# Attention loop: the last third of the tiles issued in written order, with the softmax normalisation split off and moved between filler steps

A Trainium2 kernel in Tile, reviewed for correctness before it was run.

## The reference

~~~python
import jax, jax.numpy as jnp
from jax import lax
import numpy as np
D_MODEL = 1024
BATCH = 1
SEQ = 1024
DEPTH = 1
MIX_WIDTH = D_MODEL
POOL_WIDTH = MIX_WIDTH // 2
POOL_WINDOWS = (2, 4, 8, 16)
N_POOL_GROUPS = len(POOL_WINDOWS)
POOL_GROUP = POOL_WIDTH // N_POOL_GROUPS
NA_WIDTH = MIX_WIDTH - POOL_WIDTH
NA_HEAD_DIM = 64
NA_HEADS = NA_WIDTH // NA_HEAD_DIM
GRID_W = 64
WIN_ROWS = 8
WIN_COLS = 16
COL_BLOCK = 16
COL_BAND = 2 * WIN_COLS
N_COL_BLOCKS = GRID_W // COL_BLOCK
D_FF = 4 * D_MODEL
IN_WIDTH = POOL_WIDTH + 3 * NA_WIDTH
EPS = 1e-6
kernel_name = "hybrid_pool_neighbourhood_attn_block"
def rmsnorm(x, g):
    x32 = x.astype(jnp.float32)
    y = x32 * lax.rsqrt(jnp.mean(jnp.square(x32), axis=-1, keepdims=True) + EPS)
    return y.astype(x.dtype) * g
def pool_mixer(u, w_pool, pool_scale):
    B, T, _ = u.shape
    u32 = u.astype(jnp.float32)
    cs = jnp.concatenate([jnp.zeros((B, 1, POOL_WIDTH), jnp.float32),
                          jnp.cumsum(u32, axis=1)], axis=1)
    t = jnp.arange(T)
    outs = []
    for gi, w in enumerate(POOL_WINDOWS):
        sl = slice(gi * POOL_GROUP, (gi + 1) * POOL_GROUP)
        lo = jnp.clip(t - w // 2, 0, T)
        hi = jnp.clip(t - w // 2 + w, 0, T)
        cs_g = cs[:, :, sl]
        win_sum = jnp.take(cs_g, hi, axis=1) - jnp.take(cs_g, lo, axis=1)
        mean = win_sum / (hi - lo).astype(jnp.float32)[None, :, None]
        outs.append(mean - u32[:, :, sl])
    pooled = jnp.stack(outs, axis=2).astype(u.dtype)
    mixed = jnp.einsum('btgc,gcd->btgd', pooled, w_pool)
    return mixed.reshape(B, T, POOL_WIDTH) * pool_scale
def neighbourhood_attention(q, k, v, rpb):
    B, T, H, dh = q.shape
    rows = T // GRID_W
    kr = min(WIN_ROWS, rows)
    scale = dh ** -0.5
    def to_grid(a):
        return a.reshape(B, rows, GRID_W, H, dh).transpose(0, 3, 1, 2, 4)
    q_g, k_g, v_g = to_grid(q), to_grid(k), to_grid(v)
    cols = np.arange(GRID_W)
    c0 = np.clip(cols - WIN_COLS // 2, 0, GRID_W - WIN_COLS)
    band_start = np.clip(np.arange(N_COL_BLOCKS) * COL_BLOCK - WIN_COLS // 2, 0, GRID_W - COL_BAND)
    key_cols = band_start[:, None] + np.arange(COL_BAND)
    q_cols = (np.arange(N_COL_BLOCKS) * COL_BLOCK)[:, None] + np.arange(COL_BLOCK)
    qc0 = c0[q_cols][:, :, None]
    kc = key_cols[:, None, :]
    col_ok = (kc >= qc0) & (kc < qc0 + WIN_COLS)
    dc_idx = np.clip(kc - q_cols[:, :, None] + WIN_COLS - 1, 0, 2 * WIN_COLS - 2)
    bias_c = rpb[:, :, dc_idx]
    col_ok_b = jnp.asarray(col_ok)[:, :, None, :]
    def row_block(r):
        r0 = jnp.clip(r - kr // 2, 0, rows - kr)
        k_rows = lax.dynamic_slice_in_dim(k_g, r0, kr, axis=2)
        v_rows = lax.dynamic_slice_in_dim(v_g, r0, kr, axis=2)
        k_band = jnp.take(k_rows, key_cols, axis=3)
        v_band = jnp.take(v_rows, key_cols, axis=3)
        q_row = lax.dynamic_index_in_dim(q_g, r, axis=2, keepdims=False)
        q_row = q_row.reshape(B, H, N_COL_BLOCKS, COL_BLOCK, dh)
        s = jnp.einsum('bhjqd,bhijkd->bhjqik', q_row, k_band).astype(jnp.float32) * scale
        dr_idx = r0 + jnp.arange(kr) - r + (WIN_ROWS - 1)
        bias = jnp.take(bias_c, dr_idx, axis=1).transpose(0, 2, 3, 1, 4)
        s = s + bias[None].astype(jnp.float32)
        s = jnp.where(col_ok_b, s, -jnp.inf)
        p = jax.nn.softmax(s.reshape(B, H, N_COL_BLOCKS, COL_BLOCK, kr * COL_BAND), axis=-1)
        p = p.reshape(B, H, N_COL_BLOCKS, COL_BLOCK, kr, COL_BAND).astype(v.dtype)
        o = jnp.einsum('bhjqik,bhijkd->bhjqd', p, v_band)
        return o.reshape(B, H, GRID_W, dh)
    out = lax.map(row_block, jnp.arange(rows))
    return out.transpose(1, 0, 3, 2, 4).reshape(B, T, H * dh)
def setup_inputs(seed: int = 0) -> dict:
    key = jax.random.key(seed)
    ks = jax.random.split(key, 12)
    f32 = jnp.float32
    x = jax.random.normal(ks[0], (BATCH, SEQ, D_MODEL), f32)
    norm_mix_g = 1.0 + 0.02 * jax.random.normal(ks[1], (DEPTH, D_MODEL), f32)
    w_in = jax.random.normal(ks[2], (DEPTH, D_MODEL, IN_WIDTH), f32) * D_MODEL ** -0.5
    w_pool = jax.random.normal(ks[3], (DEPTH, N_POOL_GROUPS, POOL_GROUP, POOL_GROUP), f32) * POOL_GROUP ** -0.5
    pool_scale = 1.0 + 0.1 * jax.random.normal(ks[4], (DEPTH, POOL_WIDTH), f32)
    rpb = 0.5 * jax.random.normal(ks[5], (DEPTH, NA_HEADS, 2 * WIN_ROWS - 1, 2 * WIN_COLS - 1), f32)
    w_out = jax.random.normal(ks[6], (DEPTH, MIX_WIDTH, D_MODEL), f32) * MIX_WIDTH ** -0.5
    norm_mlp_g = 1.0 + 0.02 * jax.random.normal(ks[7], (DEPTH, D_MODEL), f32)
    w_up = jax.random.normal(ks[8], (DEPTH, D_MODEL, D_FF), f32) * D_MODEL ** -0.5
    w_down = jax.random.normal(ks[9], (DEPTH, D_FF, D_MODEL), f32) * D_FF ** -0.5
    final_g = 1.0 + 0.02 * jax.random.normal(ks[10], (D_MODEL,), f32)
    return {"x": x, "norm_mix_g": norm_mix_g, "w_in": w_in, "w_pool": w_pool,
            "pool_scale": pool_scale, "rpb": rpb, "w_out": w_out,
            "norm_mlp_g": norm_mlp_g, "w_up": w_up, "w_down": w_down,
            "final_g": final_g}
def reference(x, norm_mix_g, w_in, w_pool, pool_scale, rpb, w_out,
              norm_mlp_g, w_up, w_down, final_g):
    B, T, _ = x.shape
    for l in range(DEPTH):
        h = rmsnorm(x, norm_mix_g[l])
        proj = h @ w_in[l]
        u = proj[..., :POOL_WIDTH]
        q, k, v = jnp.split(proj[..., POOL_WIDTH:], 3, axis=-1)
        q = q.reshape(B, T, NA_HEADS, NA_HEAD_DIM)
        k = k.reshape(B, T, NA_HEADS, NA_HEAD_DIM)
        v = v.reshape(B, T, NA_HEADS, NA_HEAD_DIM)
        a = pool_mixer(u, w_pool[l], pool_scale[l])
        b = neighbourhood_attention(q, k, v, rpb[l])
        x = x + jnp.concatenate([a, b], axis=-1) @ w_out[l]
        h = rmsnorm(x, norm_mlp_g[l])
        x = x + jnp.square(jax.nn.relu(h @ w_up[l])) @ w_down[l]
    return rmsnorm(x, final_g)
_drawn_inputs = setup_inputs
def setup_inputs(seed=0):
    import zlib
    import numpy as np
    out = dict(_drawn_inputs(seed))
    spreads = {}
    factors = {'norm_mix_g': 4.407, 'norm_mlp_g': 3.445, 'final_g': 2.916}
    for name, (base, spread) in spreads.items():
        noise = np.random.default_rng([zlib.crc32(name.encode()), seed]).standard_normal(out[name].shape)
        drawn = base * np.exp(spread * noise) if base else spread * noise
        out[name] = __import__('jax').numpy.asarray(drawn.astype(out[name].dtype))
    for name, factor in factors.items():
        out[name] = (out[name] * factor).astype(out[name].dtype)
    return out
~~~

## The kernel before

This version passed the check below.

Parts that the change does not touch are left out, as marked.

~~~python
from contextlib import ExitStack
import concourse.bass as bass
import concourse.tile as tile
from concourse import mybir
from concourse.masks import make_identity
from concourse._compat import with_exitstack
F32 = mybir.dt.float32
F32R = mybir.dt.float32r
AF = mybir.ActivationFunctionType
ALU = mybir.AluOpType
PSUM = bass.MemoryType.PSUM
DRAM = bass.MemoryType.DRAM
P = 128
T = 1024
D = 1024
DFF = 4096
NC8 = 8
HALF = 512
WINDOWS = (2, 4, 8, 16)
GW = 64
EPS = 1e-6
BIG = 1e30
BANDS = ((0, 24, 0), (8, 32, 1), (24, 32, 1), (40, 24, 2))
WIDTHS = (24, 32, 24)
WOFF = (0, 24, 56)
WSUM = 80
KR = 12
NPAIR = 16
NARROW, WIDE = 13, 3
EARLY = 4
LOADS, CUTS, STAGGERED = 10, 4, 4
@with_exitstack
def block_kernel(ctx, tc, x, norm_mix_g, w_in, w_pool, pool_scale, rpb, w_out,
# ... lines 34 to 43 left out
    pad0 = ctx.enter_context(tc.tile_pool(name="pad0", bufs=1))
    pad0.tile([P, 88], F32, name="padding0")
    const = ctx.enter_context(tc.tile_pool(name="const", bufs=1))
    dram = ctx.enter_context(tc.tile_pool(name="dram", bufs=1, space=DRAM))
    banks = [tc.tile_pool(name="psum", bufs=2, space=PSUM), tc.tile_pool(name="psum2", bufs=8, space=PSUM, reuse_waits="tile")]
    firstp = ExitStack()
    psum = [firstp.enter_context(banks[0])]
    small = ctx.enter_context(tc.tile_pool(name="small", bufs=4))
    pad1 = ctx.enter_context(tc.tile_pool(name="pad1", bufs=1))
    pad1.tile([P, 80], F32, name="padding1")
    ka = ctx.enter_context(tc.tile_pool(name="ka", bufs=2, side="right", reuse_waits="tile"))
    k2 = ctx.enter_context(tc.tile_pool(name="k2", bufs=5, side="right"))
    first = ExitStack()
    kb = first.enter_context(tc.tile_pool(name="kb", bufs=2, side="right"))
    k4 = first.enter_context(tc.tile_pool(name="k4", bufs=1, side="right"))
    def bank(tag):
        return psum[0].tile([P, 512], F32, tag=tag, name=f"ps_{tag}")
    def t2(name, dt=F32):
        return k2.tile([P, 512], dt, tag="k2", name=name)
    def t4(name, dt=F32):
        return k4.tile([P, 1024], dt, tag="k4", name=name, bufs=NARROW)
    def t4w(name, n=1040):
        return k4.tile([P, 1152], F32, tag="k4w", name=name, bufs=WIDE)[:, :n]
    def t16(pool, name):
        return pool.tile([P, 4096], F32R, tag="k16", name=name)
    def r32(ap):
        return ap.bitcast(F32)
    ident = const.tile([P, P], F32, name="ident")
    make_identity(nc, ident)
    mhalf = const.tile([P, 1], F32, name="mhalf")
    nc.gpsimd.memset(mhalf, -0.5)
    psc = const.tile([P, 4], F32, name="psc")
    ef = const.tile([P, 4, 16], F32, name="ef")
# ... lines 77 to 84 left out
    def rstd(ssq):
        ms = small.tile([P, 1], F32, tag="ms", name="ms")
        if len(ssq) == 2:
            nc.gpsimd.tensor_scalar(out=ms, in0=ssq[0], scalar1=ssq[1], scalar2=EPS,
                                    op0=ALU.add, op1=ALU.add)
        else:
            nc.gpsimd.tensor_scalar(out=ms, in0=ssq[0], scalar1=EPS, scalar2=None, op0=ALU.add)
        rs = small.tile([P, 1], F32, tag="rs", name="rs")
        nc.gpsimd.tensor_tensor(out=rs, in0=ms, in1=mhalf, op=ALU.pow)
        return rs
    def sumsq(src, scratch):
        ssq = small.tile([P, 1], F32, tag="ssq", name="ssq")
        nc.scalar.activation(out=scratch, in_=src, func=AF.Square, scale=D ** -0.5, accum_out=ssq)
        return ssq
    def normed(src, gs, hn):
        n = D // len(gs)
        cuts = [slice(k * n, (k + 1) * n) for k in range(len(gs))]
        rs = rstd([sumsq(src[:, c], hn[:, c]) for c in cuts])
        for c, g in zip(cuts, gs):
# ... lines 104 to 132 left out
    vd = dram.tile([T, HALF], F32, name="vd")
    ad = dram.tile([T, D], F32, name="ad")
    di = dram.tile([8, 5, 16, KR, WSUM], F32, name="di")
    df = dram.tile([8, 8, 16, 8, WSUM], F32, name="df")
    x2 = dram.tile([T, D], F32, name="x2")
    us = [dram.tile([NPAIR, P, HALF], F32, name=f"us{i}") for i in range(7)]
# ... lines 139 to 150 left out
    with ExitStack() as pv:
        vp = pv.enter_context(tc.tile_pool(name="vp", bufs=1))
        hp_ = pv.enter_context(tc.tile_pool(name="hn", bufs=2))
        wvh = vp.tile([P, NC8, HALF], F32R, name="wvh")
        wvl = vp.tile([P, NC8, HALF], F32R, name="wvl")
        gb = vp.tile([P, D], F32, name="gb")
        ones = vp.tile([1, P], F32, name="ones")
        grow = vp.tile([1, D], F32, name="grow")
# ... lines 159 to 166 left out
        tb = pv.enter_context(tc.tile_pool(name="tb", bufs=1))
        p0 = tb.tile([8, 15, 72], F32, name="p0")
        strip = tb.tile([P, 15, 32], F32, name="strip")
# ... lines 170 to 188 left out
        def norm_x(tt):
            hn = hp_.tile([P, D], F32, tag="hn", name="hn")
# ... lines 191 to 210 left out
        tf = tb.tile([P, 15, WSUM], F32, name="tf")
        ti = tb.tile([P, 16, WSUM], F32, name="ti")
# ... lines 213 to 233 left out
        def store_tables():
            for s in range(4, 9):
                nc.sync.dma_start(out=di[:, s - 4].rearrange("h b r c -> b h (r c)"),
                                  in_=ti[:, 8 - s:8 - s + KR, :])
            for a in (0, 1, 2, 3, 5, 6, 7):
                nc.sync.dma_start(out=df[:, a].rearrange("h b r c -> b h (r c)"),
# ... lines 240 to 260 left out
            if tt + 2 < NC8:
                hn = norm_x(tt + 2)
            project_v(tt)
            if tt == 3:
                build_tables()
            if tt == 3:
                weights.append(fetch(cols.pop(0)))
            if tt == 5:
                pieces(*weights[0], 2, nc.gpsimd)
                flush()
            if tt == 5:
                store_tables()
    def project(w, pss, chunks=range(NC8), blocked=False):
        for th, ps in pss:
            sl = slice(th * HALF, (th + 1) * HALF)
            for c in chunks:
                g, k = divmod(c, 4)
                ah, al = hh[g][:, k, sl], hl[g][:, k, sl]
                if blocked:
                    ah = ah.rearrange("p (r j c) -> p j r c", r=8, j=4)
                    al = al.rearrange("p (r j c) -> p j r c", r=8, j=4)
                yield from three(ps, w[0][:, c, :], w[1][:, c, :], ah, al, c == 0, c == NC8 - 1)
    mixed = {}
    def pool_group(g, loaded):
        w = WINDOWS[g]
        wgt = loaded()
        u = t4w("u")
        nc.gpsimd.memset(u[:, 0:8], 0.0)
        nc.gpsimd.memset(u[:, 1032:1040], 0.0)
        for th in range(2):
            ps = bank("pp")
            yield from project(wgt, [(th, ps)])
            nc.scalar.copy(out=u[:, 8 + th * HALF:8 + (th + 1) * HALF], in_=ps)
        wg = k2.tile([P, 512], F32, tag="k2", name="wr")[:, :P]
        nc.sync.dma_start(out=wg, in_=w_pool[g])
        wgs = k2.tile([P, 512], F32R, tag="k2", name="wgs")
        plh, pll = [], []
        sums = [u, t4w("ps0")]
        def first():
            nc.vector.tensor_tensor(out=sums[1][:, 1:1040], in0=u[:, 0:1039], in1=u[:, 1:1040], op=ALU.add)
        def double(k, lo, hi):
            s, d = sums[-1], t4w("ps1")
            nc.vector.tensor_tensor(out=d[:, lo:hi], in0=s[:, lo - k:hi - k], in1=s[:, lo + k:hi + k], op=ALU.add)
            sums.append(d)
        def mean():
            s = sums[-1]
            nl, nr = w // 2, w // 2 - 1
            nc.vector.tensor_tensor(out=s[:, 8:8 + nl], in0=s[:, 8:8 + nl], in1=ef[:, g, 0:nl], op=ALU.mult)
            if nr:
                nc.vector.tensor_tensor(out=s[:, 1032 - nr:1032], in0=s[:, 1032 - nr:1032],
                                        in1=ef[:, g, 8:8 + nr], op=ALU.mult)
            nc.vector.scalar_tensor_tensor(out=u[:, 8:1032], in0=s[:, 8:1032], scalar=1.0 / w,
                                           in1=u[:, 8:1032], op0=ALU.mult, op1=ALU.subtract)
        def weights_split():
            split(wgs[:, :P], wgs[:, P:2 * P], wg)
        def parts(k):
            if k == 0:
                plh.append(t4("plh", F32R))
                pll.append(t4("pll", F32R))
            sl = slice(k * HALF, (k + 1) * HALF)
            split(plh[0][:, sl], pll[0][:, sl], u[:, 8 + k * HALF:8 + (k + 1) * HALF])
        chain = [first]
        k, lo, hi = 1, 1, 1040
        while 2 * k < w:
            lo, hi = lo + k, hi - k
            chain.append(lambda k=k, lo=lo, hi=hi: double(k, lo, hi))
            k *= 2
        later.extend(chain + [mean, weights_split, lambda: parts(0), lambda: parts(1)])
        def last():
            mixed[g] = t4("mx")
            for th in range(2):
                sl = slice(th * HALF, (th + 1) * HALF)
                ps = bank("pp")
                yield from three(ps, wgs[:, :P], wgs[:, P:2 * P], plh[0][:, sl], pll[0][:, sl], True, True)
                nc.scalar.activation(out=mixed[g][:, sl], in_=ps, func=AF.Copy, scale=psc[:, g:g + 1])
        return last
    with ExitStack() as pt_:
        bp = pt_.enter_context(tc.tile_pool(name="bp", bufs=1))
        qk = pt_.enter_context(tc.tile_pool(name="qk", bufs=12))
        sp = pt_.enter_context(tc.tile_pool(name="sp", bufs=4))
        bias = {}
        for e in range(2):
            for rb in range(2):
                bt = bp.tile([P, KR, WSUM], F32, name=f"bias{e}{rb}")
                nc.gpsimd.memset(bt, BIG)
                bias[e, rb] = bt
        def load_bias(h, e, rb):
            bt = bias[e, rb]
            if rb == 0:
                nc.sync.dma_start(out=bt[64:128], in_=di[h, 0:4].rearrange("s b r c -> (s b) r c"))
                nc.sync.dma_start(out=bt[0:64, 0:8, :], in_=df[h, 0:4].rearrange("s b r c -> (s b) r c"))
            else:
                nc.sync.dma_start(out=bt[0:80], in_=di[h].rearrange("s b r c -> (s b) r c"))
                nc.sync.dma_start(out=bt[80:128, 4:12, :], in_=df[h, 5:8].rearrange("s b r c -> (s b) r c"))
        def load_v(hp, j):
            c0, w, _ = BANDS[j]
            raw = t2("vraw").rearrange("p (c n) -> p c n", c=4)
            for c in range(4):
                src = bass.AP(vd.tensor, vd.offset + (c * 4 * GW + c0) * HALF + hp * P,
                              [[GW * HALF, 4], [HALF, w], [1, P]])
                nc.sync.dma_start(out=raw[:4 * w, c, :], in_=src)
            return raw
        def split_v(raw, j):
            w = BANDS[j][1]
            vhl = t4("vhl", F32R).rearrange("p (c s d) -> p c s d", c=4, s=4)
            split(vhl[:4 * w, :, 0:4:3, :], vhl[:4 * w, :, 1:3, :],
                  raw[:4 * w].rearrange("p c (e d) -> p c e d", e=2), lo_eng=nc.gpsimd)
            return vhl
        def tq(name):
            return qk.tile([P, T], F32R, tag="qk", name=name)
        def side(e):
            return slice(64 * e, 64 * e + 64), slice(64 - 64 * e, 128 - 64 * e)
        ready = {}
        def project_qk(hp, loaded, last_first=False):
            kl = [tq("kl") for _ in range(2)]
            q1 = [tq("q1") for _ in range(2)]
            k1 = [tq("k1") for _ in range(2)]
            ready[hp] = q1, k1, kl
            wgt = loaded()
            for th in range(2):
                ps = bank("pp")
                yield from project(wgt, [(th, ps)], blocked=True)
                for e in range(2):
                    me, ot = side(e)
                    psj = ps[me].rearrange("p (j n) -> p j n", j=4)
                    q5 = q1[e].rearrange("p (j b n) -> p j b n", j=4, b=2)
                    nc.scalar.mul(out=q5[me, :, th], in_=psj, mul=-0.125)
                    nc.vector.scalar_tensor_tensor(
                        out=q5[ot, :, th], in0=psj, scalar=-0.125,
                        in1=r32(q5[me, :, th]), op0=ALU.mult, op1=ALU.subtract)
            def evac(th, ps):
                sl = slice(th * HALF, (th + 1) * HALF)
                for e in range(2):
                    me, ot = side(e)
                    nc.scalar.copy(out=k1[e][me, sl], in_=ps[me])
                    nc.vector.tensor_tensor(out=kl[e][me, sl], in0=ps[me],
                                            in1=r32(k1[e][me, sl]), op=ALU.subtract)
                    nc.sync.dma_start(out=r32(k1[e][ot, sl]), in_=r32(k1[e][me, sl]))
                    nc.sync.dma_start(out=r32(kl[e][ot, sl]), in_=r32(kl[e][me, sl]))
            wgt = loaded()
            if last_first:
                pss = [(th, bank("pp")) for th in range(2)]
                yield from project(wgt, pss, range(4))
                yield from project(wgt, pss, range(4, NC8))
                for th, ps in pss:
                    evac(th, ps)
            else:
                for th in range(2):
                    ps = bank("pp")
                    yield from project(wgt, [(th, ps)])
                    evac(th, ps)
        tiles = [(hp, j, e, rb) for hp in range(4) for j in range(4) for e in range(2) for rb in range(2)]
        bs, vraw, vhls, state = [], {}, {}, {}
        def scores(i):
            hp, j, e, rb = tiles[i]
            q1, k1, kl = ready[hp]
            c0, w, jt = BANDS[j]
            n = KR * w
            ks = (slice(4 * rb, 4 * rb + KR), slice(c0, c0 + w))
            qt = q1[e][:, (2 * j + rb) * P:(2 * j + rb + 1) * P]
            ps = bank("S")
            nc.tensor.matmul(ps[:, :n], qt, k1[e].rearrange("p (r c) -> p r c", c=GW)[:, ks[0], ks[1]],
                             start=True, stop=False)
            nc.tensor.matmul(ps[:, :n], qt, kl[e].rearrange("p (r c) -> p r c", c=GW)[:, ks[0], ks[1]],
                             start=False, stop=True)
            s = sp.tile([P, 384], F32, tag="s", name="s")
            mn = small.tile([P, 1], F32, tag="mn", name="mn")
            nc.vector.tensor_tensor_reduce(
                out=s[:, :n].rearrange("p (r c) -> p r c", c=w),
                in0=ps[:, :n].rearrange("p (r c) -> p r c", c=w),
                in1=bias[e, rb][:, :, WOFF[jt]:WOFF[jt] + w],
                scale=1.0, scalar=3e38, op0=ALU.add, op1=ALU.min, accum_out=mn)
            if j == 3 and hp < 3:
                load_bias(2 * hp + 2 + e, e, rb)
            return s, mn
        def softmax(i, s, mn):
            n = KR * BANDS[tiles[i][1]][1]
            sm = small.tile([P, 1], F32, tag="sm", name="sm")
            nc.scalar.activation(out=s[:, :n], in_=s[:, :n], func=AF.Exp,
                                 bias=mn, scale=-1.0, accum_out=sm)
            ri = small.tile([P, 1], F32, tag="ri", name="ri")
            nc.vector.reciprocal(out=ri, in_=sm)
            nc.gpsimd.tensor_scalar(out=s[:, :n], in0=s[:, :n], scalar1=ri,
                                    scalar2=1.0, op0=ALU.mult, op1=ALU.mult)
        def turned(i, s):
            w = BANDS[tiles[i][1]][1]
            pt = bank("T")
            for c in range(3):
                nc.tensor.transpose(pt[:4 * w, c * P:(c + 1) * P], s[:, c * 4 * w:(c + 1) * 4 * w], ident)
            pth = sp.tile([P, 3, 2, P], F32R, tag="pth", name="pth", bufs=2)
            split(pth[:4 * w, :, 0, :], pth[:4 * w, :, 1, :],
                  pt[:4 * w, :3 * P].rearrange("p (c q) -> p c q", c=3))
            return pth
        def values(i, pth):
            hp, j, e, rb = tiles[i]
            w = BANDS[j][1]
            if rb == 0:
                state["po"] = bank("O")
            po = state["po"]
            for c in range(3):
                nc.tensor.matmul(po[:, 256 * rb:256 * rb + 256],
                                 vhls[hp, j][:4 * w, c + rb, 2 * e:2 * e + 2, :],
                                 pth[:4 * w, c, :, :], start=(c == 0), stop=(c == 2))
            return po
        def gathered(i, po):
            hp, j, e, rb = tiles[i]
            if rb == 0:
                return
            me, ot = side(e)
            pov = po.rearrange("p (r l q) -> p r l q", r=2, l=2)
            o1 = sp.tile([P, 2, P], F32, tag="o1", name="o1", bufs=2)
            nc.scalar.copy(out=o1[me], in_=pov[ot, :, 0, :])
            nc.vector.tensor_tensor(out=o1[me], in0=pov[me, :, 0, :], in1=o1[me], op=ALU.add)
            bv = bs[hp].rearrange("p (r c) -> p r c", c=GW)[me, :, 16 * j:16 * j + 16]
            nc.vector.tensor_tensor(
                out=bv, in0=pov[me, :, 1, :].rearrange("p r (a b) -> p r a b", b=16),
                in1=o1[me].rearrange("p r (a b) -> p (r a) b", b=16), op=ALU.add)
        def wo_half(i):
            wos[i] = t16(ka, "woh"), t16(ka, "wol")
            for c in range(4):
                wo_chunk(i, c)
        def wo_chunk(i, c):
            raw = t4("woraw")
            nc.sync.dma_start(out=raw, in_=w_out[i * HALF + c * P:i * HALF + (c + 1) * P, :])
            cs = slice(c * D, (c + 1) * D)
            pieces(wos[i][0][:, cs], wos[i][1][:, cs], raw, 2, nc.gpsimd if c % 2 else None)
        def out_half(ms, wo, tt, nh, ps):
            tl = slice((tt % 4) * P, (tt % 4 + 1) * P)
            for c in range(4):
                sl = slice(c * D + nh * HALF, c * D + (nh + 1) * HALF)
                yield from three(ps, ms[c][:, 0, tl], ms[c][:, 1, tl], wo[0][:, sl], wo[1][:, sl],
                                 c == 0, c == 3)
        def m_split(src, th, t):
            m = t.rearrange("p (l t) -> p l t", l=2)
            split(m[:, 0, :], m[:, 1, :], src[:, th * HALF:(th + 1) * HALF])
            return m
        def m_attn(h, th, t):
            mb[th].append(m_split(bs[h], th, t))
        wos, acc = {}, {}
        ma, mb = [[], []], [[], []]
        def out_pools():
            wos[1] = t16(kb, "woh"), t16(kb, "wol")
            for th in range(2):
                for n, tt in enumerate(((1, 2, 3, 0), (4, 5, 6, 7))[th]):
                    if n % 2 == 0:
                        wo_chunk(1, 2 * th + n // 2)
                    xt = t4("xt")
                    nc.sync.dma_start(out=xt, in_=x[tt * P:(tt + 1) * P, :])
                    for nh in range(2):
                        nsl = slice(nh * HALF, (nh + 1) * HALF)
                        ps = bank("pp")
                        yield from out_half(ma[th], wos[0], tt, nh, ps)
                        nc.vector.tensor_tensor(out=xt[:, nsl], in0=ps, in1=xt[:, nsl], op=ALU.add)
                    if tt:
                        nc.sync.dma_start(out=ad[tt * P:(tt + 1) * P, :], in_=xt)
                    else:
                        acc[0] = xt
                    if th == 0:
                        later.append(lambda g=n: ma[1].append(m_split(mixed[g], 1, tq("msp"))))
                    elif tt < 7:
                        later.append(lambda h=tt - 4: m_attn(h, 0, t4("msp", F32R)))
                if th == 0:
                    flush()
        def filler():
            finish = None
            for o in order[1:]:
                if isinstance(o, str):
                    steps = project_qk(int(o[1]), loaded, o == "q3")
                else:
                    steps = pool_group(o, loaded)
                if finish:
                    for _ in range(40):
                        next(steps)
                        yield
                    flush()
                    yield from finish()
                    finish = None
                if o == "q3":
                    later.extend(lambda g=g: ma[0].append(m_split(mixed[g], 0, t4("msp", F32R))) for g in range(4))
                    for _ in range(32):
                        next(steps)
                        yield
                    flush()
                    wo_half(0)
                finish = yield from steps
            flush()
            yield from out_pools()
        for e in range(2):
            for rb in range(2):
                load_bias(e, e, rb)
        run(project_qk(0, loaded))
        vraw[0, 0] = load_v(0, 0)
        vhls[0, 0] = split_v(vraw[0, 0], 0)
        vraw[0, 1] = load_v(0, 1)
        fill = enumerate(filler())
        state["done"], state["acc"] = 0, acc
        def pump(upto):
            while state["done"] < upto:
                k = next(fill, None)
                if k is None:
                    return
                state["done"] += 1
                step(k[0])
        soft, turn = {}, {}
        for i in range(len(tiles) + 3):
            if i < len(tiles):
                hp, j, e, rb = tiles[i]
                if (j, e, rb) == (0, 0, 0):
                    bs.append(t4("bt"))
                soft[i], mn = scores(i)
            if i - 2 in soft:
                turn[i - 2] = turned(i - 2, soft.pop(i - 2))
            if i < len(tiles):
                softmax(i, soft[i], mn)
                if i % 4 == 1:
                    v = i // 4 + 1
                    if v < 16:
                        vhls[divmod(v, 4)] = split_v(vraw[divmod(v, 4)], v % 4)
                    if v + 1 < 16:
                        vraw[divmod(v + 1, 4)] = load_v(*divmod(v + 1, 4))
            at = 11 * i if i < 46 else 506 + (i - 46) * 8.4
            pump(at + 5)
            po = values(i - 3, turn.pop(i - 3)) if i - 3 in turn else None
            pump(at + 11)
            if po is not None:
                gathered(i - 3, po)
        for _, k in fill:
            step(0)
        flush()
        m_attn(3, 0, t4("msp", F32R))
    hb = ctx.enter_context(tc.tile_pool(name="hb", bufs=5, reuse_waits="tile"))
    def t_op(pool):
        return pool.tile([P, 2, 4, HALF], F32R, tag="h" if pool is hb else "k16", name="hop")
    ops = {i: t_op(hb) for i in (1, 5, 2, 3, 4)}
    ops.update({i: t_op(ka) for i in (6, 7)})
    raw_early, early = {}, {}
    def load_early(b):
        raw = t4("uraw").rearrange("p (c n) -> p c n", c=NC8)
        nc.sync.dma_start(out=raw, in_=w_up[:, 2 * b * P:(2 * b + 1) * P]
                          .rearrange("(c p) n -> p c n", p=P))
        raw_early[b] = raw
    firstp.close()
    psum[0] = ctx.enter_context(banks[1])
    ctx.enter_context(tc.manual_schedule())
    def bank(name):
        return psum[0].tile([P, 512], F32, tag="b", name=f"ps_{name}")
    lows = []
    def low(key, lo, src, hi):
        lows.append((key, lambda: nc.vector.tensor_tensor(out=lo, in0=src, in1=r32(hi), op=ALU.subtract)))
    def due(*keys):
        while any(k in keys for k, _ in lows):
            lows.pop(0)[1]()
    def vec(out, in0, in1, op):
        nc.vector.tensor_tensor(out=out, in0=in0, in1=in1, op=op)
        if lows:
            lows.pop(0)[1]()
    def cut2(key, hi, lo, src):
        nc.scalar.copy(out=hi, in_=src)
        low(key, lo, src, hi)
    def split_early(b):
        raw, out = raw_early[b], []
        for k in range(2):
            s = t4("us", F32R).rearrange("p (l c n) -> p l c n", l=2, c=4)
            cut2(("us", b, k), s[:, 0], s[:, 1], raw[:, 4 * k:4 * k + 4, :])
            out.append(s)
        early[b] = out
    def product(ps, s, t, more=False):
        for c in range(4):
            run(three(ps, s[:, 0, c], s[:, 1, c], t[:, 0, c], t[:, 1, c], c == 0 and not more, c == 3, more))
    def op_split(i, tsl, src):
        cut2(("op", i), ops[i][:, 0, :, tsl], ops[i][:, 1, :, tsl], src)
    halves = {}
    def raws_of(t0):
        if t0 not in halves:
            if t0 == 3:
                bb = [t2("b"), t2("b")]
            else:
                t = t4("both")
                bb = [t[:, :HALF], t[:, HALF:]]
            halves[t0] = [x.rearrange("p (k t) -> p k t", k=4) for x in bb]
        return halves[t0]
    def turn(hn):
        pts = []
        for g in range(2):
            pt = bank("t")
            for k in range(4):
                c = 4 * g + k
                nc.tensor.transpose(pt[:, k * P:(k + 1) * P], hn[:, c * P:(c + 1) * P], ident)
            pts.append(pt.rearrange("p (k t) -> p k t", k=4))
        return pts
    def operands(pts, tt):
        th, t0 = divmod(tt, 4)
        tsl = slice(t0 * P, (t0 + 1) * P)
        b11, b21 = raws_of(t0)
        if th == 0:
            def first_half():
                for i, b, pv in zip((1, 2), (b11, b21), pts):
                    nc.scalar.copy(out=b, in_=pv)
                    op_split(i, tsl, b)
            return [first_half]
        t1, t2_, b22 = [t2("t").rearrange("p (k t) -> p k t", k=4) for _ in range(3)]
        def sub(i, d, x, y):
            vec(d, x, y, ALU.subtract)
            op_split(i, tsl, d)
        def start():
            nc.scalar.copy(out=b22, in_=pts[1])
            sub(5, t1, pts[0], b11)
        def last():
            due(("op", 7))
            sub(4, b21, t2_, b21)
            op_split(3, tsl, b22)
        return [start, lambda: sub(6, t2_, pts[1], t1), lambda: sub(7, b11, t2_, b11), last]
    acc = state["acc"]
    def load_acc(tt):
        if tt < NC8:
            a = acc[tt] = t4w("acc", D)
            nc.sync.dma_start(out=a, in_=ad[tt * P:(tt + 1) * P, :])
    load_acc(1)
    gb2 = t4w("gb2", D)
    nc.sync.dma_start(out=gb2, in_=norm_mlp_g[0].partition_broadcast(P))
    px, pe, pw, pz = {}, {}, {}, {}
    r11, r12, r21, r22 = {}, {}, {}, {}
    hns, rest = {}, []
    def out_tile(tt):
        while rest:
            rest.pop(0)()
        a = acc[tt]
        for nh in range(2):
            nsl = slice(nh * HALF, (nh + 1) * HALF)
            ps = bank("o")
            run(out_half(mb[tt // 4], wos[1], tt, nh, ps))
            vec(a[:, nsl], ps, a[:, nsl], ALU.add)
        nc.sync.dma_start(out=x2[tt * P:(tt + 1) * P, :], in_=a)
        load_acc(tt + 2)
        hns[tt] = t4("hn2")
        rs = rstd([sumsq(a, hns[tt])])
        rest.append(lambda: nc.vector.scalar_tensor_tensor(out=hns[tt], in0=a, scalar=rs, in1=gb2,
                                                           op0=ALU.mult, op1=ALU.mult))
    def m_second(h):
        m = t4("msp", F32R).rearrange("p (l t) -> p l t", l=2)
        cut2(("mb1", h), m[:, 0], m[:, 1], bs[h][:, HALF:])
        mb[1].append(m)
    def halfway(tt, other=None):
        steps = operands(turn(hns.pop(tt)), tt)
        steps[:] = steps[:2] + rest + ([other] if other else []) + steps[2:]
        rest.clear()
        for s in steps:
            s()
    def relu_square(r):
        nc.scalar.activation(out=r, in_=r, func=AF.Relu)
        nc.scalar.activation(out=r, in_=r, func=AF.Square)
    def early_pair(b):
        due(("us", b, 0), ("us", b, 1), ("op", 1), ("op", 2))
        px[b], pe[b] = bank("x"), bank("e")
        product(px[b], early[b][0], ops[1])
        product(pe[b], early[b][1], ops[2])
    def early_done(b):
        t = t4("r11")
        r, m = t[:, :HALF], t[:, HALF:]
        nc.scalar.copy(out=m, in_=px[b])
        vec(r, pe[b], m, ALU.add)
        relu_square(r)
        nc.scalar.dma_start(out=us[0][b], in_=r)
    m_second(0)
    m_second(1)
    for tt in range(4):
        if tt == 3:
            load_early(0)
        out_tile(tt)
        if tt < 2:
            m_second(tt + 2)
        if tt:
            halfway(tt - 1)
    due(*[("mb1", k) for k in range(4)])
    out_tile(4)
    split_early(0)
    halfway(3)
    load_early(1)
    due(("us", 0, 0), ("us", 0, 1))
    last = EARLY - 1
    for b in range(last):
        out_tile(5 + b)
        def other():
            split_early(b + 1)
            if b:
                early_done(b - 1)
        halfway(4 + b, other)
        early_pair(b)
        due(("us", b + 1, 0), ("us", b + 1, 1))
        if b + 2 < EARLY:
            load_early(b + 2)
    while rest:
        rest.pop(0)()
    last_steps = operands(turn(hns.pop(7)), 7)
    early_pair(last)
    last_steps.pop(0)()
    while len(lows) > 1:
        lows.pop(0)[1]()
    first.close()
    wr = ctx.enter_context(tc.tile_pool(name="wr", bufs=3, side="right", reuse_waits="tile"))
    sp_ = ctx.enter_context(tc.tile_pool(name="sp_", bufs=10, side="right", reuse_waits="tile"))
    u2 = ctx.enter_context(tc.tile_pool(name="u2", bufs=15, side="right", reuse_waits="tile"))
    raws, temps = {}, {}
    def load_up(b):
        raws[b] = wr.tile([P, NC8, 2 * P], F32, tag="raw", name="wraw")
        nc.sync.dma_start(out=raws[b], in_=w_up[:, 2 * b * P:2 * (b + 1) * P]
                          .rearrange("(c p) n -> p c n", p=P))
    for b in range(3):
        load_up(b)
    cuts, left_cuts = {}, {}
    def cut(b, i):
# ... lines 772 to 775 left out
        if i == 5:
            src = temps[b] = sp_.tile([P, 4, P], F32, tag="t", name="t", bufs=2)
# ... lines 778 to 787 left out
        s = cuts[b, i] = sp_.tile([P, 2, 4, P], F32R, tag="s", name="s")
# ... lines 789 to 794 left out
    def tu(name):
        return u2.tile([P, HALF], F32, tag="u", name=name)
# ... lines 797 to 862 left out
    def quarter(*homes):
        ts = [None, None]
        def part(b, n=1):
            k = b // 8
            if ts[k] is None:
                pool = homes[k]
                ts[k] = pool.tile([P, 8, HALF], F32, tag="h" if pool is hb else "k16", name="pq")
            return ts[k][:, b % 8:b % 8 + n, :]
        return part
    def kept(name):
        last = sp_.tile([P, HALF], F32, tag="t", name=name, bufs=2) if name == "m167" else tu(name)
# ... lines 874 to 886 left out
    def load_d(i, b):
        if b % 2:
            return
        if b % 4 == 0:
            loaded_u[i, b // 4] = wr.tile([P, 4, HALF], F32, tag="raw", name="ur")
# ... lines 892 to 896 left out
    def cut_pair(i, b):
# ... lines 898 to 903 left out
        for src in (u[:, b % 4:b % 4 + 1, :], right(b)):
            t = sp_.tile([P, 2, HALF], F32R, tag="s", name="st")
# ... lines 906 to 919 left out
    for n, x in enumerate(seq):
# ... lines 921 to 932 left out
        if lazy and x[1] != 7 and (n % 2 or n > 24):
            lazy.pop(0)()
        left = len(seq) - 1 - n
        if left <= 5:
            for _ in range(2):
# ... lines 938 to 976 left out
    def prepared(tt):
        scr = t2("scr")
        q = const.tile([P, 1], F32, name=f"q{tt}")
# ... lines 980 to 983 left out
    def after(i, b):
# ... lines 985 to 998 left out
        elif b == 2:
# ... lines 1000 to 1003 left out
            elif i == 3:
                residual(c[16], 0, 1)
                misc = hb.tile([P, 4, D], F32, tag="h", name="misc")
# ... lines 1007 to 1019 left out
    for n, (i, b) in enumerate(order_d):
        if n + LOADS < len(order_d):
            load_d(*order_d[n + LOADS])
        if n + CUTS < len(order_d):
            cut_pair(*order_d[n + CUTS])
        if b == 0:
# ... lines 1026 to 1038 left out
    ready = []
    def scaled():
        tt, z, y, rs = ready.pop(0)
        rows = slice((4 + tt) * P, (5 + tt) * P)
# ... lines 1043 to 1046 left out
    for tt in range(4):
# ... lines 1048 to 1053 left out
        if ready:
            scaled()
        ms = small.tile([P, 1], F32, tag="ms", name="ms")
        nc.vector.tensor_tensor(out=ms, in0=ssq, in1=ssq22[tt], op=ALU.add)
        rs = small.tile([P, 1], F32, tag="rs", name="rs")
        nc.gpsimd.tensor_tensor(out=rs, in0=ms, in1=mhalf, op=ALU.pow)
        nc.vector.tensor_tensor(out=z, in0=z, in1=gf[0][:, :HALF], op=ALU.mult)
        ready.append((tt, z, y, rs))
    scaled()
_INS = ['x', 'norm_mix_g', 'w_in', 'w_pool', 'pool_scale', 'rpb', 'w_out',
        'norm_mlp_g', 'w_up', 'w_down', 'final_g']
_OUTS = [((1, 1024, 1024), 'float32')]
def kernel(**inputs):
# ... lines 1067 to 1073 left out
    for name in _INS:
        a = _np.ascontiguousarray(inputs[name])
        arrays[f"in_{name}_dram"] = a
        args.append(nc.dram_tensor(f"in_{name}_dram", a.shape, _mybir.dt.from_np(a.dtype), kind="ExternalInput").ap())
    for i, (shape, dtype) in enumerate(_OUTS):
        dt = _mybir.dt.from_np(_np.dtype(dtype))
        args.append(nc.dram_tensor(f"out_{i}_dram", shape, dt, kind="ExternalOutput").ap())
# ... lines 1081 to 1085 left out
~~~

## The change

From tile 40 on, the attention loop is put under `tc.manual_schedule()`, so that scores, transposes, value matmuls and the filler projections issue in the order the loop writes them. The softmax is cut in two: `softmax` keeps the exponential and its sum, and `scaled` does the reciprocal and the multiplication. In the hand-ordered part `scaled` comes after the first `pump`, so that VectorE and GpSimd do not stall waiting for the exponential. The ordered section closes before the MLP pools open, where the existing manual schedule takes over.

~~~diff
--- before.py
+++ after.py
@@ -437,8 +437,11 @@
             n = KR * BANDS[tiles[i][1]][1]
             sm = small.tile([P, 1], F32, tag="sm", name="sm")
             nc.scalar.activation(out=s[:, :n], in_=s[:, :n], func=AF.Exp,
                                  bias=mn, scale=-1.0, accum_out=sm)
+            return sm
+        def scaled(i, s, sm):
+            n = KR * BANDS[tiles[i][1]][1]
             ri = small.tile([P, 1], F32, tag="ri", name="ri")
             nc.vector.reciprocal(out=ri, in_=sm)
             nc.gpsimd.tensor_scalar(out=s[:, :n], in0=s[:, :n], scalar1=ri,
                                     scalar2=1.0, op0=ALU.mult, op1=ALU.mult)
@@ -561,34 +564,42 @@
                     return
                 state["done"] += 1
                 step(k[0])
         soft, turn = {}, {}
+        in_order = ExitStack()
         for i in range(len(tiles) + 3):
+            if i == 40:
+                in_order.enter_context(tc.manual_schedule())
             if i < len(tiles):
                 hp, j, e, rb = tiles[i]
                 if (j, e, rb) == (0, 0, 0):
                     bs.append(t4("bt"))
                 soft[i], mn = scores(i)
             if i - 2 in soft:
                 turn[i - 2] = turned(i - 2, soft.pop(i - 2))
             if i < len(tiles):
-                softmax(i, soft[i], mn)
+                sm = softmax(i, soft[i], mn)
+                if i < 40:
+                    scaled(i, soft[i], sm)
                 if i % 4 == 1:
                     v = i // 4 + 1
                     if v < 16:
                         vhls[divmod(v, 4)] = split_v(vraw[divmod(v, 4)], v % 4)
                     if v + 1 < 16:
                         vraw[divmod(v + 1, 4)] = load_v(*divmod(v + 1, 4))
             at = 11 * i if i < 46 else 506 + (i - 46) * 8.4
             pump(at + 5)
+            if 40 <= i < len(tiles):
+                scaled(i, soft[i], sm)
             po = values(i - 3, turn.pop(i - 3)) if i - 3 in turn else None
             pump(at + 11)
             if po is not None:
                 gathered(i - 3, po)
         for _, k in fill:
             step(0)
         flush()
         m_attn(3, 0, t4("msp", F32R))
+        in_order.close()
     hb = ctx.enter_context(tc.tile_pool(name="hb", bufs=5, reuse_waits="tile"))
     def t_op(pool):
         return pool.tile([P, 2, 4, HALF], F32R, tag="h" if pool is hb else "k16", name="hop")
     ops = {i: t_op(hb) for i in (1, 5, 2, 3, 4)}
~~~

## The check

The check is the build for the chip, then a run in the instruction-level simulator with its race detector on. The run must end, and the outputs must be finite and agree with the reference within bounds. The ways it can end:

A. it passes
B. a data race: two accesses to the same memory (SBUF, PSUM or DRAM) that nothing orders, a PSUM bank conflict among them
C. a semaphore race: a wait that different increments can meet, or an increment or clear that is not ordered with a wait and can change what the wait sees
D. deadlock or hang: instructions wait on each other for ever, whether the build finds the cycle, the simulator stops, or the run times out
E. NaN or inf turns up in an output or on the way
F. wrong values: finite, but they differ from the reference by more than the check allows
G. a read of memory that was never written or still holds another tile's data, or an access out of bounds
H. the build refuses the kernel: no space, an operand or instruction that the hardware rules do not allow, or a check of the builder such as low-precision accumulation
I. the chip stops the program with an error

## The review, before the run

**Split of softmax.** `sm` is returned and used in the same trip. `scaled(i, soft[i], sm)` runs before `turned(i)`, which pops `soft[i]` two trips later, so the data order and values are unchanged. The later `def scaled():` rebinds the name only after this loop has ended. Safe.

**Small rings in written order.**
- `s` (4 slots) holds at most tiles i, i-1 and i-2.
- `pth` (2 slots) holds i-2 and i-3.
- `mn`, `sm` and `ri` (4 slots each) are short-lived.
- PSUM `S` and `T` (2 slots each) are evacuated in the trip that fills them. `O` (2 slots) spans a pair of tiles and is read in `gathered`.
- `qk` (12 slots) holds hp 2 and hp 3. The `tq("msp")` tiles come about step 529, after `scores(47)`, so they fit.

**Step count.** Each projection half is 24 steps, a pool group is 48 and its `last` is 6. The filler before `out_pools` is therefore 4·48 + 3·96 + 4·6 = 504 steps, which matches the 506 in `at`. `q3` must follow every pool group, because its lambdas read all of `mixed`. It spans about steps 402 to 504, and `wo_half(0)` is reached just after step 480. That is the second `pump` of i = 43, inside the manual section.

**Ring `k4`, `bufs=NARROW`, 13 slots.** This place deserves the least trust. The live tiles in written order at `wo_half(0)` include:
- `bt`: `bs[0]`, `bs[1]`, `bs[2]`, all needed until `m_attn` and `m_second`. That is 3.
- `mx`: `mixed[0..3]`, whose second halves are split only by lambdas appended inside `out_pools`. That is 4.
- `msp`: `ma[0]`, four tiles forced out by the `flush()` before `wo_half(0)` and read until the first half of `out_pools` ends. That is 4.
- `vhl`: number v is written at i = 4v-3 and last read by `values(4v+3)` at i = 4v+6. At i = 43, v = 10 and v = 11 are live. That is 2.

The total is at least 13, so the ring is full. `wo_chunk` then does `raw = t4("woraw")` and loads it, which needs a 14th slot. Among these, the next release is v = 10, after `values(43)` at i = 46.

With free reordering this is harmless: the load waits while the exponential, transposes and value matmuls overtake it. In written order it closes a cycle. The weight cuts of `woraw` sit in the engine streams before `turned(43)` splits `pth` at i = 45. `values(43)` needs that `pth`, and the slot needs `values(43)`. The Trainium skill's PSUM page says ScalarE, VectorE and GpSimd queues are strict FIFO, so nothing can overtake at run time either.

The result does not hang on the hidden cadence of `later`:
- At i = 45, `split_v` writes v = 12 while v = 10 and v = 11 are live: at least 3 + 4 + 4 + 3 = 14.
- At the start of `out_pools`, `xt = t4("xt")` again meets at least 3 + 4 + 4 + 3 = 14. The first `mixed` release is queued only after that tile row is finished. Its two `pp` banks are drained by the VectorE add that needs `xt`, and later score reductions queue behind that add.

The older manual section does fit. After two `m_second` calls and the first `hn2` it holds roughly 11 `k4` tiles, so its success says nothing about this one.

**Races.** Tile still derives the waits, and no hand-written semaphores are added. DRAM stores and loads are unchanged.

**Uninitialised reads and numerics.** No new buffer or index appears, and the arithmetic is the same.

**Builder rules.** `in_order.close()` comes before the pools of `pt_` close and before the second `manual_schedule`, so the two sections do not nest. No operand changes.

The expected failure is a slot deadlock on `k4`, found when the kernel is built. It would pass only if the manual schedule let work overtake a blocked allocation.

Chances: A 0.16, B 0.02, C 0.01, D 0.74, E 0.01, F 0.01, G 0.01, H 0.03, I 0.01.

Forecast: D.

## The result

The version deadlocked.

~~~text
DeadlockException: Deadlock detected!
Tile vhl_2475 (needed by I-2476, InstTensorCopy from kernel.py::83) is waiting for a slot of tag 'k4' of pool 'k4' (bufs=13); all of that tag's slots are held by bt_1523, bt_2240, bt_861, mx_1553, mx_1789, mx_2379, plh_2439, pll_2440, vhl_2297, wh_2033, wh_2228, wl_2034, wl_2229.
Tile ps_pp_2605 (needed by I-2606, InstMatmult from kernel.py::115) is waiting for a slot of tag 'pp' of pool 'psum' (bufs=2); all of that tag's slots are held by ps_pp_2533, ps_pp_2594.
If the tiles on a line above must be live at the same time, raise bufs= for their tag or give some of them another tag.
  line 1092, in kernel: with _tile.TileContext(nc, schedule_with_timeline_sim=True) as tc:
~~~

## Why

**The fault.** `if i == 40:` / `in_order.enter_context(tc.manual_schedule())` fixes the issue order of a stretch whose written order needs more `k4` slots than `NARROW` (13). Under free scheduling, later work could overtake a blocked first write and give a slot back. From trip 40 it cannot.

**Which trips the message means.** The message pairs `vhl_2475` with I-2476 and `ps_pp_2605` with I-2606, so tiles and instructions appear to share one running number.
- `bt_2240` is the third `bt`, made at the top of trip 32. Inside the loop, `vhl` tiles appear only at `i % 4 == 1`. Between `bt_1523` and `bt_2240`, 16 trips take 717 numbers, about 45 each. `vhl_2297` is therefore trip 33 (v = 9). `vhl_2475`, 178 numbers later, is trip 37 (v = 10), before the section.
- The pool groups, `q1` and `q2` with three `finish` parts come to 192 + 192 + 18 = 402 steps. Forty steps of `q3` reach 442, and the last group's `finish` starts at step 443. That is the first `pump` of trip 40, which goes to 445.
- `ps_pp_2594` fits the first half of that `last()`. Three matmuls are 2595 to 2597, and `scaled(40)` is 2598 to 2600 (`ri` and two instructions). `values(37)` is 2601 to 2603, the activation into `mixed[g]` is 2604, the next bank is 2605 and its matmul I-2606. The count lands exactly.

**The cycle, in code order.**
1. `vhl_2475` (trip 37) waits for a `k4` slot. All 13 holders carry lower numbers, so they are earlier: three `bt`, three `mx`, `plh`, `pll`, `vhl_2297` and four weight tiles.
2. In trip 40 the fourth `mx` needs a slot of the same tag, behind `vhl_2475`. Its first write is the activation that empties `ps_pp_2594`, so that bank stays held.
3. `ps_pp_2533` fits the second half of the `q3` query projection. It still lacks 8 of its 24 matmuls, which are written after `finish`.
4. Both `pp` slots are therefore held, and I-2606 waits for one.
5. `plh` and `pll` are read last by the half that I-2606 opens. `vhl_2297` is read last by `values(39)` in trip 42, which on the PE stands behind I-2606. The `mx` and `bt` tiles are last read later still, and the four weight tiles too are read behind I-2606 if they are those of `q3`.

No holder can release, so `vhl_2475` never gets its slot. The demand at trip 40 is 13 + 1 + 1 = 15 against 13. In the version before, no fixed order kept `values(38)` and `values(39)` behind I-2606, so `vhl_2297` could be released. That version passed.

**Repair.** No repaired version is shown. The smallest one the evidence supports is to drop the `if i == 40:` entry, so that this loop is scheduled freely again (not run). That removes the fixed PE order on which step 5 rests, and so should cure this cycle. The full return to the version before is the form known to pass. Raising `NARROW` to 15 or more would also meet this count, but whether SBUF has the room, and whether later trips fit, is not shown (not run).

Splitting `softmax` into `softmax` and `scaled` has no part in the cycle. The message names only `k4` and `pp`.

**Not settled.** The code that makes `wh` and `wl` is left out. That they are the two `q3` weight pairs fits, because the first set still has reads to come, but it is not proved. How the section treats instructions traced before it is not shown either. By the count above, `ps_pp_2594` from inside the section got its slot while `vhl_2475` from before it waited, which speaks against a full barrier.

## On a chip

The build refuses the kernel, so no program reaches a chip. If this order were forced there, it would most likely hang: the Trainium skill's PSUM page says that ScalarE, VectorE and GpSimd queues are strict FIFO and that matmuls start and complete in program order, so `values(39)` could not overtake the blocked matmul. That is an inference from the page and the code, not a run.

## The review in hindsight

The forecast was right in letter and tag, and in the general mechanism. The deciding step was counting live `k4` tiles in written order and asking whether each release stood behind the blocked first write in a stream that could no longer be reordered.

The place was wrong. The review put the first failure at `wo_half(0)` in trip 43, but the build stopped on a tile of trip 37 and a matmul of trip 40. It had the step total (504) and placed `q3` at "about steps 402 to 504". It did not ask where the last pool group's `finish` falls: 402 + 40 = 442, so trip 40. There `plh`, `pll` and a fourth `mx` are live together.

Its PSUM line covered `S`, `T` and `O` but left out `pp` at that spot. `finish` opens two `pp` banks, one after the other, while the `q3` projection still holds one, and `pp` has two slots. That was visible in `filler` and `last`.

The printed names alone give 3 `bt`, 4 `mx`, 2 parts and 2 `vhl`, which is 11 of 13. The four `wh` and `wl` tiles that close the count come from lines left out, so missing them is no fault. The review's own points at trips 43 and 45 and in `out_pools` were never reached and remain not run.

## What to carry to other kernels

When a freely scheduled stretch is put into written order, count every tag's live tiles in written order from a few trips before the switch, since tiles allocated before it may be released only inside it. Count at each place where one generator interrupts another, because the interrupted part keeps its PSUM banks and operands. Follow a blocked first write through every ring it touches: here a full SBUF ring kept a two-slot PSUM ring full, and that held back the reader that would have freed the SBUF slot. A pass under free scheduling does not show that the written order fits.
